# A change to a kernel

A Trainium2 kernel in raw Bass. Each change is traced through the code before it is run; then its result is given, and at the end why.

## The inputs

From the reference program:

~~~python
D_MODEL = 1024
BATCH = 1
SEQ = 256
DEPTH = 1
DEC_BATCH = 1
DEC_SEQ = 64
PAST_LEN = 512
CHUNK = 64
Q_BLOCK = 128
FOX_HD = 64
FOX_HEADS = (D_MODEL // 2) // FOX_HD
FOX_W = FOX_HEADS * FOX_HD
DIFF_HD = 64
DIFF_HEADS = (D_MODEL // 2) // (2 * DIFF_HD)
DIFF_W = DIFF_HEADS * 2 * DIFF_HD
MIX_WIDTH = FOX_W + DIFF_W
OFF_FQ = 0
OFF_FK = OFF_FQ + FOX_W
OFF_FV = OFF_FK + FOX_W
OFF_FF = OFF_FV + FOX_W
OFF_DQ = OFF_FF + FOX_HEADS
OFF_DK = OFF_DQ + DIFF_W
OFF_DV = OFF_DK + DIFF_W
IN_COLS = OFF_DV + DIFF_W
NUM_BUCKETS = 32
MAX_DISTANCE = 128
N_EXPERTS = 32
TOP_K = 4
D_FF = D_MODEL
SWIGLU_LIMIT = 7.0
SWIGLU_ALPHA = 1.702
PLE_DIM = 256
NORM_EPS = 1e-6
SUBLN_EPS = 1e-5
NEG_INF = -1e30
FORGET_BIAS_INIT = 2.0
kernel_name = "fox_diff_hybrid_moe_stream_step"
_drawn_inputs = setup_inputs
def setup_inputs(seed: int = 0) -> dict:
    key = jax.random.key(seed)
    ks = iter(jax.random.split(key, 40))
    f32 = jnp.float32
    def nrm(shape, scale=1.0):
        return jax.random.normal(next(ks), shape, f32) * scale
    inp = {}
    inp["x_prompt"] = nrm((BATCH, SEQ, D_MODEL))
    inp["x_sample"] = nrm((DEC_BATCH, DEC_SEQ, D_MODEL))
    inp["p_prompt"] = nrm((DEPTH, BATCH, SEQ, PLE_DIM))
    inp["p_sample"] = nrm((DEPTH, DEC_BATCH, DEC_SEQ, PLE_DIM))
    inp["cache_fox_k"] = nrm((DEPTH, DEC_BATCH, PAST_LEN, FOX_HEADS, FOX_HD))
    inp["cache_fox_v"] = nrm((DEPTH, DEC_BATCH, PAST_LEN, FOX_HEADS, FOX_HD))
    inp["cache_fox_logf"] = jax.nn.log_sigmoid(FORGET_BIAS_INIT + nrm((DEPTH, DEC_BATCH, PAST_LEN, FOX_HEADS)))
    inp["cache_diff_k"] = nrm((DEPTH, DEC_BATCH, PAST_LEN, DIFF_HEADS, 2, DIFF_HD))
    inp["cache_diff_v"] = nrm((DEPTH, DEC_BATCH, PAST_LEN, DIFF_HEADS, 2 * DIFF_HD))
    inp["g_mix"] = 1.0 + nrm((DEPTH, D_MODEL), 0.02)
    inp["w_in"] = nrm((DEPTH, D_MODEL, IN_COLS), D_MODEL ** -0.5)
    inp["b_forget"] = FORGET_BIAS_INIT + nrm((DEPTH, FOX_HEADS), 0.1)
    inp["diff_lambda"] = nrm((DEPTH, 4, DIFF_HD), 0.1)
    inp["diff_subln_g"] = 1.0 + nrm((DEPTH, 2 * DIFF_HD), 0.02)
    inp["rel_bias_table"] = nrm((NUM_BUCKETS, DIFF_HEADS), 0.1)
    inp["w_o"] = nrm((DEPTH, MIX_WIDTH, D_MODEL), MIX_WIDTH ** -0.5)
    inp["g_ffn"] = 1.0 + nrm((DEPTH, D_MODEL), 0.02)
    inp["w_router"] = nrm((DEPTH, D_MODEL, N_EXPERTS), D_MODEL ** -0.5)
    inp["b_router"] = nrm((DEPTH, N_EXPERTS), 0.01)
    inp["w_gate"] = nrm((DEPTH, N_EXPERTS, D_MODEL, D_FF), D_MODEL ** -0.5)
    inp["b_gate"] = nrm((DEPTH, N_EXPERTS, D_FF), 0.01)
    inp["w_up"] = nrm((DEPTH, N_EXPERTS, D_MODEL, D_FF), D_MODEL ** -0.5)
    inp["b_up"] = nrm((DEPTH, N_EXPERTS, D_FF), 0.01)
    inp["w_down"] = nrm((DEPTH, N_EXPERTS, D_FF, D_MODEL), D_FF ** -0.5)
    inp["b_down"] = nrm((DEPTH, N_EXPERTS, D_MODEL), 0.01)
    inp["g_ple"] = 1.0 + nrm((DEPTH, D_MODEL), 0.02)
    inp["w_ple_gate"] = nrm((DEPTH, D_MODEL, D_MODEL), D_MODEL ** -0.5)
    inp["w_ple_proj"] = nrm((DEPTH, PLE_DIM, D_MODEL), PLE_DIM ** -0.5)
    inp["g_final"] = 1.0 + nrm((D_MODEL,), 0.02)
    return inp
def setup_inputs(seed=0):
    import zlib
    import numpy as np
    out = dict(_drawn_inputs(seed))
    spreads = {}
    factors = {'b_gate': 8.0, 'b_up': 8.0, 'b_down': 8.0, 'g_ple': 44.966, 'g_final': 7.454}
    for name, (base, spread) in spreads.items():
        noise = np.random.default_rng([zlib.crc32(name.encode()), seed]).standard_normal(out[name].shape)
        drawn = base * np.exp(spread * noise) if base else spread * noise
        out[name] = jnp.asarray(drawn.astype(out[name].dtype))
    for name, factor in factors.items():
        out[name] = (out[name] * factor).astype(out[name].dtype)
    return out
~~~

## The kernel

This version passes the check below. Parts that the changes do not touch are left out, as marked.

~~~python
# ... lines 1 to 4 stand in the diff
from concourse import mybir
F32 = mybir.dt.float32
I32 = mybir.dt.int32
U32 = mybir.dt.uint32
ALU = mybir.AluOpType
ACT = mybir.ActivationFunctionType
AXX = mybir.AxisListType.X
P = 128
D = 1024
DC = D // P
SEQ, DEC, PAST = 256, 64, 512
NTOK = SEQ + DEC
ROWS = [128, 128, 64]
COL = [64, 192, 0]
NT = 3
FH, HD = 8, 64
DH = 4
GW = 512
# ... lines 23 to 27 left out
EPS, SUB_EPS = 1e-6, 1e-5
# ... lines 29 to 31 left out
KEYS = PAST + NTOK
SLOTS = 64
RUNS = NTOK // SLOTS
EXTRA = NTOK * TOPK // (SLOTS + 1) + 1
ITEMS = NE + EXTRA
COLS = ITEMS + 2
FAR = 4096
# ... lines 39 to 44 stand in the diff
BW = 640
def t5_ranges():
    nb, me = NB // 2, NB // 4
    rels = list(range(-(PAST + P - 1), P))
# ... lines 49 to 59 left out
def build(nc, A, O):
    ctx = ExitStack()
    with ctx:
        def sb(name, shape, dt=F32):
            return ctx.enter_context(nc.sbuf_tensor(name, shape, dt))
        def sem(name):
            return ctx.enter_context(nc.semaphore(name))
        ps = ctx.enter_context(nc.psum_tensor("ps", [P, 8, 512], F32))
        psf = ps[:, :, :].rearrange("p b n -> p (b n)")
        ring = sb("ring", [P, RING, DC * 512])
        early = sb("early", [P, 2, DC * 512])
        X = sb("X", [P, NT, D])
        H = sb("H", [P, NT, D])
        hT = sb("hT", [P, DC, NTOK])
        area = sb("area", [P, 9216])
        def piece(slot):
            return ring[:, slot, :].rearrange("p (c n) -> p c n", c=DC)
        qT = [area[:, x * 1280:(x + 1) * 1280].rearrange("p (m n) -> p m n", m=4) for x in range(2)]
        kT = [area[:, 2560 + x * 3328:2560 + (x + 1) * 3328].rearrange("p (m n) -> p m n", m=4) for x in range(2)]
        kcache = [ring[:, 5, x * 2048:(x + 1) * 2048].rearrange("p (t n) -> p t n", t=4) for x in range(2)]
        vnew = [ring[:, 5, x * 1536:(x + 1) * 1536].rearrange("p (t n) -> p t n", t=3) for x in range(2)]
        vcache = [early[:, 0, x * 2048:(x + 1) * 2048].rearrange("p (t n) -> p t n", t=4) for x in range(2)]
        relb = early[:, 1, 0:4 * BW].rearrange("p (h n) -> p h n", h=4)
        o = 4 * BW
        upto = early[:, 1, o:o + 576]
# ... lines 85 to 88 left out
        S = ring[:, 1, 0:4 * SW].rearrange("p (b n) -> p b n", b=4)
        PTs = ring[:, 2, 0:1408].rearrange("p (b n) -> p b n", b=2)
        logs = ring[:, 2, 1408:1408 + 2 * KEYS].rearrange("p (b n) -> p b n", b=2)
        krow = [ring[:, 0, x * 1536:(x + 1) * 1536].rearrange("p (t n) -> p t n", t=3) for x in range(2)]
        CT = ring[0:FH, 5, 3072:3072 + KEYS]
# ... lines 94 to 125 left out
        ident = sb("ident", [P, P])
        below = sb("below", [P, P])
        ones = sb("ones", [P, P])
# ... lines 129 to 134 left out
        subg = sb("subg", [P, P])
        z = sb("z", [P, 4, NT * FH])
        LF = sb("LF", [P, NT, FH])
        LC = sb("LC", [P, 4, FH])
        cq = sb("cq", [P, NT, FH])
# ... lines 140 to 142 left out
        ssd = sb("ssd", [P, NT, DH])
        mx = sb("mx", [P, 16, NT])
        rs = sb("rs", [P, 16, NT])
# ... lines 146 to 155 left out
        rowi = sb("rowi", [P, 1], U32)
        far = sb("far", [P, 1])
# ... lines 158 to 165 stand in the diff
        pT = ring[:, 2, 2048:2688].rearrange("p (c n) -> p c n", c=2)
        prow = ring[:, 3, 0:768].rearrange("p (t n) -> p t n", t=NT)
        gfin = ring[:, 3, 768:1792]
        tsig = ring[:, 3, 1792:2816]
        Yg = [v.rearrange("p (k n) -> p k n", n=D) for v in (ring[:, 4, :], ring[:, 5, :], area[:, 0:TOPK * D])]
        yscr = nc.dram_tensor("expert_rows", [NTOK * TOPK * 2, GW], F32, kind="Internal").ap()
        cscr = nc.dram_tensor("running_logs", [FH, KEYS], F32, kind="Internal").ap()
        rvec = nc.dram_tensor("rel_vector", [DH, 768], F32, kind="Internal").ap()
# ... lines 174 to 182 stand in the diff
        gT_ps, gT_sb = sem("gT_ps"), sem("gT_sb")
        hT_ps, hT_sb = sem("hT_ps"), sem("hT_sb")
        kc_ps, kc_sb = sem("kc_ps"), sem("kc_sb")
        ff_ps, zabs, lse, lf_ok = sem("ff_ps"), sem("zabs"), sem("lse"), sem("lf_ok")
        ct_ps, ct_sb = sem("ct_ps"), sem("ct_sb")
        u_ps, u_sb = sem("u_ps"), sem("u_sb")
        kr_ps, kr_sb = sem("kr_ps"), sem("kr_sb")
        s_ps, s_sb, exp_ok, prob_ok = sem("s_ps"), sem("s_sb"), sem("exp_ok"), sem("prob_ok")
        pt_ps, pt_sb, o_ps, o_sb = sem("pt_ps"), sem("pt_sb"), sem("o_ps"), sem("o_sb")
        sub_ss, sub_rstd, mixed_ok = sem("sub_ss"), sem("sub_rstd"), sem("mixed_ok")
# ... lines 193 to 196 left out
        items_ok, scatter_turn = sem("items_ok"), sem("scatter_turn")
        wst = [sem(f"wst{i}") for i in range(RING)]
        piece_used = sem("piece_used")
        pick_ok, sel_ok, rows_ps, rows_sb, rownum_ok = [sem(n) for n in ("pick_ok", "sel_ok", "rows_ps", "rows_sb", "rownum_ok")]
        tokT_ps, tok_ok, actT_ps, actT_ok = [sem(n) for n in ("tokT_ps", "tok_ok", "actT_ps", "actT_ok")]
        g_sb, sig_ok, up_sb, act_ok = sem("g_sb"), sem("sig_ok"), sem("up_sb"), sem("act_ok")
        y_sb, rowi_ok, y_dma, yrow_free = sem("y_sb"), sem("rowi_ok"), sem("y_dma"), sem("yrow_free")
        pair_ok, need_ok, rank_ps, table_ps = sem("pair_ok"), sem("need_ok"), sem("rank_ps"), sem("table_ps")
        tail_in = [sem(f"tail_in{i}") for i in range(3)]
# ... lines 206 to 223 stand in the diff
        wexp = [A[n][0].rearrange("e (h p c) n -> e h p c n", h=2, c=QC) for n in ("w_gate", "w_up", "w_down")]
        UNITS = [(1, u // 2, u % 2) for u in range(8)] + [(0, h // 2, h % 2) for h in range(8)]
# ... lines 226 to 233 stand in the diff
        def item(i, d=0):
            return (i[0], i[1] + d)
# ... lines 236 to 241 left out
        def down(tile, n):
            return tile[n * SLOTS:(n + 1) * SLOTS, :]
        @block.sync
        def _(sp):
            sp.dma_start(X[:, 0:2, :], A["x_prompt"][0].rearrange("(t p) n -> p t n", p=P)).then_inc(x_in, 16)
            sp.dma_start(X[0:DEC, 2, :], A["x_sample"][0]).then_inc(x_in, 16)
            for x, n in enumerate(("cache_fox_k", "cache_diff_k")):
# ... lines 249 to 284 stand in the diff
            sp.wait_ge(o_ps, NO)
            for s in (1, 2, 5):
                load(0, s)
            for r, nm in enumerate(("b_gate", "b_up", "b_down")):
# ... lines 289 to 316 left out
        def _(pool):
            g = nc.gpsimd
            n = 0
            def link(ins):
                nonlocal n
                n += 1
                ins.then_inc(pool_seq, 1)
                pool.wait_ge(pool_seq, n)
# ... lines 325 to 338 left out
            def power(tile, width, scale, eps, src_sem, src_n, dst_sem):
                pool.wait_ge(src_sem, src_n)
                link(g.tensor_scalar(tile, tile, scale, eps, ALU.mult, ALU.add))
                g.tensor_tensor(tile, tile, half[0:tile.shape[0], 0:width], ALU.pow).then_inc(dst_sem, 1)
# ... lines 343 to 347 left out
            link(g.memset(zvec, 0.0))
            link(g.memset(bvec, 0.0))
            pool.wait_ge(tab_in, 16)
            ranges, first = t5_ranges()
# ... lines 352 to 362 stand in the diff
                g.dma_start(O[nm + "_s"][0, 0], vnew[x][0:DEC, 2, :]).then_inc(out_dma, 16)
            pool.wait_ge(kr_sb, 16)
# ... lines 365 to 373 stand in the diff
            g.iota(tok4[:, :], [[TOPK * P, NT]], base=TOPK - FAR, channel_multiplier=TOPK, allow_small_or_imprecise_dtypes=True)
            link(g.iota(iota_x, [[1, EXTRA]], base=0, channel_multiplier=0, allow_small_or_imprecise_dtypes=True))
# ... lines 376 to 407 left out
        def _(act_e):
            s = nc.scalar
            n = 0
            def link(ins):
                nonlocal n
                n += 1
                ins.then_inc(act_seq, 1)
                act_e.wait_ge(act_seq, n)
# ... lines 416 to 431 left out
            s.dma_start(subg[:, :], A["diff_subln_g"].to_broadcast([P, P])).then_inc(small_in, 16)
            s.dma_start(br[:, :], A["b_router"].to_broadcast([P, NE])).then_inc(small_in, 16)
            s.dma_start(gE[:, :, :], A["g_ffn"][0].rearrange("(h p c) -> p h c", h=2, c=QC)).then_inc(small_in, 16)
            s.dma_start(wr[:, :, :], A["w_router"][0].rearrange("(c p) n -> p c n", p=P)).then_inc(small_in, 16)
            act_e.wait_ge(gT_sb, 1)
            evac_T(0, 0)
            act_e.wait_ge(zabs, 1)
            act_e.wait_ge(consts, 2)
# ... lines 440 to 459 stand in the diff
            def evac_PT(i):
                act_e.wait_ge(pt_ps, i + 1)
                if i >= 2:
                    act_e.wait_ge(o_ps, i - 1)
                s.activation(PTs[:, i % 2, 0:384], ps[:, 4, 0:384], ACT.Copy)
                s.activation(PTs[:, i % 2, 384:640], ps[:, 5, 0:256], ACT.Copy)
                s.activation(PTs[0:64, i % 2, 640:704], ps[0:64, 5, 256:320], ACT.Copy).then_inc(pt_sb, 1)
            def evac_O(i):
                act_e.wait_ge(o_ps, i + 1)
                w, c0 = (P, GW + i * P) if i < DH else (HD, (i - DH) * HD)
# ... lines 470 to 493 stand in the diff
            for t in range(NT):
                act_e.wait_ge(x1_ok, 2 * (t + 1))
                squares(1, t)
            for t in range(NT):
                r = ROWS[t]
                act_e.wait_ge(top_ok, t + 1)
                s.activation(w4[0:r, t, :], top[0:r, t, 0:TOPK], ACT.Exp, bias=wsum[0:r, 0, t:t + 1],
                             accum_out=wsum[0:r, 1, t:t + 1]).then_inc(w_exp, 1)
            def token_rows(i):
                act_e.wait_ge(rows_ps, lin(i, 1, 1))
                s.activation(tok_rows, ps[:, ROWS_BANK, :], ACT.Copy).then_inc(rows_sb, 1)
# ... lines 505 to 516 stand in the diff
            n1 = act_e.value_load(cnti[0:1, 0:1], min_val=NE - 1, max_val=ITEMS - 1)
            with act_e.Fori(0, n1) as j:
                trip((j, 1))
            act_e.wait_ge(pT_ps, 1)
            s.activation(pT, psf[:, 0:1024].rearrange("p (c n) -> p c n", c=2)[:, :, 0:NTOK], ACT.Copy).then_inc(pT_sb, 1)
            for t in range(NT):
                r = ROWS[t]
                act_e.wait_ge(pj_ps, t + 1)
# ... lines 525 to 548 left out
        def _(pe):
            T = nc.tensor
            def mm(out, lhsT, rhs, first, last):
                return T.matmul(out, lhsT, rhs, start=first, stop=last)
# ... lines 553 to 572 left out
            pe.wait_ge(kc_sb, 7)
# ... lines 574 to 578 left out
            def cumsums():
                pe.wait_ge(lf_ok, 1)
# ... lines 581 to 628 stand in the diff
                    key0 = {0: PAST + DEC, 1: PAST + DEC, 2: 0}[t]
                    cuts = [lo] + ([512] if lo < 512 < hi else []) + [hi]
                    for a0, a1 in zip(cuts, cuts[1:]):
# ... lines 632 to 640 stand in the diff
                    pe.wait_ge(pt_sb, i)
                B = S[:, OUTS[i][0] % 4, :]
                for j in range(3):
                    T.transpose(ps[:, 4, j * P:(j + 1) * P], B[:, j * P:(j + 1) * P], ident[:, :])
                for j in range(4):
                    T.transpose(ps[:, 5, j * DEC:(j + 1) * DEC], B[0:DEC, 384 + j * P:384 + (j + 1) * P], ident[0:DEC, 0:DEC])
                T.transpose(ps[0:DEC, 5, 4 * DEC:5 * DEC], B[0:DEC, 896:960], ident[0:DEC, 0:DEC]).then_inc(pt_ps, 1)
# ... lines 648 to 656 stand in the diff
                mm(ps[:, b, P:P + w], PT[:, 2 * P:3 * P], vnew[x][:, 1, c0:c0 + w], False, True)
                for j in range(4):
                    mm(ps[0:DEC, b, 2 * P:2 * P + w], PT[:, 384 + j * DEC:384 + (j + 1) * DEC], vcache[x][:, j, c0:c0 + w], j == 0, False)
# ... lines 660 to 706 stand in the diff
                r = ROWS[t]
                pe.wait_ge(rows_ok, NT + t + 1)
# ... lines 709 to 713 left out
            def logits(t):
                r = ROWS[t]
                pe.wait_ge(hn_sb, t + 1)
                pe.wait_ge(x1_ok, t + 1)
                for c in range(DC):
# ... lines 719 to 726 stand in the diff
            normed_to_T(0)
            project_out(1, 1)
# ... lines 729 to 745 left out
            def gather(i):
                pe.wait_ge(pick_ok, lin(i, 1, 1))
                for t in range(NT):
                    r = ROWS[t]
                    for n in range(2):
                        mm(down(ps[:, ROWS_BANK, :], n), pick[0:r, t, :], H[0:r, t, n * GW:(n + 1) * GW], t == 0, t == NT - 1)
                for t in range(NT):
                    r = ROWS[t]
                    for n in range(2):
                        last = mm(down(ps[:, NUM_BANK, 0:1], n), pick[0:r, t, :], slotc[0:r, t:t + 1], t == 0, t == NT - 1)
                last.then_inc(rows_ps, 1)
# ... lines 757 to 760 left out
            def tokens(i):
                pe.wait_ge(rows_sb, lin(i, 1, 1))
                columns_of(tok_rows, TOK_BANK).then_inc(tokT_ps, 1)
            def bias(r, b):
# ... lines 765 to 773 left out
            def trip(i):
# ... lines 775 to 779 left out
                bias(1, U_BANK)
                product(i, 2, tokT, U_BANK)
                product(i, 3, tokT, U_BANK)
# ... lines 783 to 795 stand in the diff
            mm(ps[0:1, TAB_BANK, 101:102], need, ones[:, 0:1], True, True).then_inc(rank_ps, 1)
            tokens(FIRST)
            pe.wait_ge(pair_ok, 1)
            mm(ps[0:1, TAB_BANK, 128:128 + EXTRA], eid, pairs, True, True)
            mm(ps[:, TAB_BANK, 160:160 + EXTRA], pair_of, pairs, True, True).then_inc(table_ps, 1)
# ... lines 801 to 845 left out
        def _(dve):
            V = nc.vector
            n = 0
            def link(ins):
                nonlocal n
                n += 1
                ins.then_inc(dve_seq, 1)
                dve.wait_ge(dve_seq, n)
# ... lines 854 to 873 left out
            V.scalar_tensor_tensor(z[:, 1, :], z[:, 0, :], -1.0, z[:, 0, :], ALU.mult, ALU.max).then_inc(zabs, 1)
            dve.wait_ge(lse, 1)
            V.scalar_tensor_tensor(LF[:, :, :].rearrange("p t h -> p (t h)"), z[:, 0, :], 0.0, z[:, 3, :], ALU.min, ALU.subtract).then_inc(lf_ok, 1)
            for i in range(2):
                ins = V.tensor_tensor(dlam[:, 128 * i:128 * i + 64], dlam[:, 128 * i:128 * i + 64], dlam[:, 128 * i + 64:128 * i + 128], ALU.mult)
# ... lines 879 to 888 stand in the diff
            link(V.tensor_scalar(subg[:, :], subg[:, :], 1.0 - LAMBDA_INIT, None, ALU.mult))
            dve.wait_ge(rel_in, 16)
            link(V.memset(relb[0:CHUNK, :, 576:640], NEG))
            def new_key_rows():
                for g8 in range(8):
# ... lines 894 to 901 stand in the diff
                if u >= 4:
                    dve.wait_ge(pt_ps, OUT_OF[u - 4] + 1)
                o = 512 * score_bank(u)
                h = u - 2 * DH
                if x == 0:
                    dve.wait_ge(logs_in[h % 2], 16 * (h // 2 + 1))
                for t in range(NT):
                    r = ROWS[t]
                    src, dst = psf[0:r, o + SC[t][0]:o + SC[t][1]], S[0:r, u % 4, SC[t][0]:SC[t][1]]
                    if x == 1:
                        ins = V.tensor_tensor(dst, src, relb[0:r, m, BC[t][0]:BC[t][1]], ALU.add)
                    else:
                        k0 = 0 if t == 2 else PAST + DEC
# ... lines 915 to 931 left out
            def weights(i):
                us = OUTS[i]
                dve.wait_ge(exp_ok, us[-1] + 1)
                for u in us:
                    for t in range(NT):
                        r = ROWS[t]
                        ins = V.reciprocal(ri[0:r, u, t:t + 1], rs[0:r, u, t:t + 1])
                if len(us) == 1:
                    ins.then_inc(prob_ok, 1)
                    return
                link(ins)
                for t in range(NT):
                    r = ROWS[t]
                    ins = V.scalar_tensor_tensor(cc[0:r, i, t:t + 1], rs[0:r, us[0], t:t + 1], lam[0:r, 1:2], ri[0:r, us[1], t:t + 1], ALU.mult, ALU.mult)
                link(ins)
                for t in range(NT):
                    r = ROWS[t]
# ... lines 949 to 977 stand in the diff
                src = ps[0:r, 2 * t + h, :] if t < 2 else down(ps[:, 4, :], h)
                V.tensor_tensor(X[0:r, t, h * GW:(h + 1) * GW], src, X[0:r, t, h * GW:(h + 1) * GW], ALU.add).then_inc(x1_ok, 1)
            def normed_T(t):
                r = ROWS[t]
                dve.wait_ge(hn_ps, t + 1)
                V.tensor_tensor(hT[:, :, COL[t]:COL[t] + r], psf[:, 6 * 512:8 * 512].rearrange("p (c n) -> p c n", n=P)[:, :, 0:r],
                                gT[:, 8:16].unsqueeze(2).to_broadcast([P, DC, r]), ALU.mult).then_inc(hn_sb, 1)
# ... lines 985 to 1143 left out
    arrays, ins, outs = {}, {}, {}
# ... lines 1145 to 1147 left out
        ins[name] = nc.dram_tensor("in_" + name, arr.shape, F32, kind="ExternalInput").ap()
    for name, shape in _OUTS:
        outs[name] = nc.dram_tensor("out_" + name, shape, F32, kind="ExternalOutput").ap()
# ... lines 1151 to 1159 left out
~~~

## The check

Each version is built for the chip and then run in the instruction-level simulator with its race detector on. The run must end, and the outputs must be finite and agree with the reference within bounds. A version can fail by a data race, a semaphore race, a deadlock, NaN or inf, wrong values, a read of memory that it has not written, or a refusal by the build. The simulator fills memory that was never written with NaN and refuses most reads of bytes that still belong to an earlier tile. The race detector takes semaphore waits and drains, with what follows from them, as order. Queue order serves between TensorE's matmuls and transposes, except in the row-tile case below; on another engine it does not order a compute instruction's write after an earlier compute instruction's read, whatever the distance. It also counts as data races, when nothing orders them, two engines on one PSUM bank and 32-partition quadrant, reads included; two matmuls from different row tiles of one tiling mode into one bank and quadrant; and two Pool instructions in which different Q7 cores both read or both write the same 16 partitions, the cores being counted from each operand's start partition. A wait on an engine's compute instruction covers its earlier compute instructions. Most reads of SBUF or PSUM bytes last written under another tensor's name are refused, padding included.

## Change 1, to the kernel above

~~~diff
--- before.py
+++ after.py
@@ -1,4 +1,5 @@
 from contextlib import ExitStack
+import itertools
 import math
 import numpy as np
 import concourse.bass as bass
@@ -39,6 +40,7 @@
 RING = 6
 PPI = 6
 QC = 4
+CHUNK_SLOTS = 8
 SC = [(0, 128), (128, 384), (384, 960)]
 SW = 960
 BC = [(512, 640), (384, 640), (0, 576)]
@@ -158,8 +160,12 @@
         gE = sb("gE", [P, 2, QC])
         itemtab = sb("itemtab", [1, COLS], I32)
         cnti = sb("cnti", [1, 1], I32)
-        bvec = area[0:DH, 0:768]
-        zvec = area[0:DH, 768:1536]
+        bvec = ring[0:DH, 2, 3072:3840]
+        zvec = ring[0:DH, 1, 0:768]
+        squares_of = ring[:, 2, 3072:4096].rearrange("p (t n) -> p t n", t=2)
+        chunks = ring[:, 3:5, :].rearrange("p b n -> p (b n)")
+        wv = piece(0)
+        wout = [piece(3), piece(4)]
         wple = early[:, :, :].rearrange("p b n -> p (b n)").rearrange("p (c n) -> p c n", c=DC)
         ple = ring[:, 0, 0:NT * D].rearrange("p (t n) -> p t n", t=NT)
         wproj = ring[:, 2, 0:2048].rearrange("p (c n) -> p c n", c=2)
@@ -174,9 +180,9 @@
         rscr = nc.dram_tensor("rel_by_distance", [DH, P, 769], F32, kind="Internal").ap()
         x_in, g_in, small_in, kc_in, vc_in, ff_in, tab_in = [sem(n) for n in ("x_in", "g_in", "small_in", "kc_in", "vc_in", "ff_in", "tab_in")]
         bias_in, rel_out, rel_rows, rel_in, out_dma = [sem(n) for n in ("bias_in", "rel_out", "rel_rows", "rel_in", "out_dma")]
-        wpre = [sem(f"wpre{i}") for i in range(8)]
+        wqk = [sem(f"wqk{i}") for i in range(CHUNK_SLOTS)]
+        wv_in, wout_in = sem("wv_in"), sem("wout_in")
         consts = sem("consts")
-        relvec = sem("relvec")
         logs_out, logs_in = sem("logs_out"), [sem("logs_in0"), sem("logs_in1")]
         dve_seq, act_seq, pool_seq = sem("dve_seq"), sem("act_seq"), sem("pool_seq")
         sumsq, rstd_ok, rows_ok = sem("sumsq"), sem("rstd_ok"), sem("rows_ok")
@@ -206,18 +212,32 @@
         yg = [sem(f"yg{i}") for i in range(NT)]
         x2_ok, pT_ps, pT_sb, pj_ps, pj_sb, gt_ps, tg_ok, x3_ok = [sem(n) for n in ("x2_ok", "pT_ps", "pT_sb", "pj_ps", "pj_sb", "gt_ps", "tg_ok", "x3_ok")]
         block = ctx.enter_context(nc.Block())
-        PRE_SLOT = [0, 1, 2, 3, 4, 0, 3, 4]
         OFF_D = OFF_FF + FH
-        PRE_COL = [OFF_D, OFF_D + GW, OFF_D + 2 * GW, 0, GW, 2 * GW]
-        GROUPS = [4, 8, 11, 15, 19, 22]
-        PRODUCTS = [(pc, m) for pc, kind in enumerate("qkvqkv") for m in range(3 if kind == "v" else 4)]
-        FILL = [1, 1, 2, 1, 2, 1, 2, 1]
-        FILLED = [GROUPS[2] + sum(FILL[:u]) for u in range(len(FILL) + 1)]
+        OFF = {(1, "q"): OFF_D, (1, "k"): OFF_D + GW, (1, "v"): OFF_D + 2 * GW, (0, "q"): 0, (0, "k"): GW, (0, "v"): 2 * GW}
+        PRODUCTS = [(1, "q", 0), (1, "k", 0),
+                    (1, "q", 1), (1, "k", 1), (1, "v", 0), (1, "v", 1), (1, "v", 2),
+                    (1, "q", 2), (1, "k", 2),
+                    (1, "q", 3), (1, "k", 3), (0, "v", 0),
+                    (0, "q", 0), (0, "k", 0), (0, "v", 1),
+                    (0, "v", 2), (0, "q", 1), (0, "k", 1),
+                    (0, "q", 2), (0, "k", 2),
+                    (0, "q", 3), (0, "k", 3)]
+        BEFORE, EARLY = 2, 7
+        FILL = [5, 2, 3, 3, 3, 2, 2, 0, 0]
+        FILLED = [BEFORE + sum(FILL[:p]) for p in range(len(FILL) + 1)]
         assert FILLED[-1] == len(PRODUCTS)
+        CHUNKS = [i for i, (x, kind, m) in enumerate(PRODUCTS) if kind != "v"]
         def product_bank(i):
-            return i % 6 if i < GROUPS[2] else 2 + i % 2
+            return (4, 7, 4, 7, 5, 6, 4)[i] if i < EARLY else 7
+        def bank_before(i):
+            return max([k for k in range(i) if product_bank(k) == product_bank(i)], default=None)
+        def chunk(k):
+            o = (k % CHUNK_SLOTS) * DC * P
+            return chunks[:, o:o + DC * P].rearrange("p (c n) -> p c n", c=DC)
+        def out_bank(i):
+            return 6 + (i % 2 if i >= 8 else 0)
         def score_bank(u):
-            return 2 * (u % 2) if u >= len(FILL) else 0
+            return 2 * (u % 2)
         OUT_PRE = 10 * 16
         w_in = A["w_in"][0].rearrange("(c p) n -> p c n", p=P)
         w_o = A["w_o"][0].rearrange("(c p) n -> p c n", p=P)
@@ -226,8 +246,9 @@
         OUTS = [(2 * i, 2 * i + 1) for i in range(DH)] + [(8 + h,) for h in range(FH)]
         OUT_OF = {u: i for i, us in enumerate(OUTS) for u in us}
         NU, NO = len(UNITS), len(OUTS)
-        def ends(u):
-            return OUT_OF[u] if 0 <= u < NU and OUTS[OUT_OF[u]][-1] == u else None
+        PAIRS = NU // 2
+        def outs_of(p):
+            return [i for i, us in enumerate(OUTS) if 0 <= p < PAIRS and us[0] // 2 == p]
         def lin(i, m, a=0):
             reg, c = i
             return c * m + a if reg is None else reg * m + (c * m + a)
@@ -249,36 +270,43 @@
                 sp.dma_start(kcache[x], A[n].rearrange(RE[n], p=P)).then_inc(kc_in, 16)
             sp.dma_start(wff[:, :, :], w_in[:, :, OFF_FF:OFF_FF + FH]).then_inc(ff_in, 16)
             sp.dma_start(LC[:, :, :], A["cache_fox_logf"][0, 0].rearrange("(t p) h -> p t h", p=P)).then_inc(ff_in, 16)
-            def load_pre(i):
-                src = w_in[:, :, PRE_COL[i]:PRE_COL[i] + GW] if i < 6 else w_o[:, :, (i - 6) * GW:(i - 5) * GW]
-                sp.dma_start(piece(PRE_SLOT[i]), src).then_inc(wpre[i], 16)
-            for i in range(5):
-                load_pre(i)
+            def load_chunk(k):
+                x, kind, m = PRODUCTS[CHUNKS[k]]
+                o = OFF[x, kind] + m * P
+                sp.dma_start(chunk(k), w_in[:, :, o:o + P]).then_inc(wqk[k % CHUNK_SLOTS], 16)
+            def load_values(x):
+                sp.dma_start(wv, w_in[:, :, OFF[x, "v"]:OFF[x, "v"] + GW]).then_inc(wv_in, 16)
+            for k in range(4):
+                load_chunk(k)
+            load_values(1)
+            for k in range(4, CHUNK_SLOTS):
+                load_chunk(k)
             for x, n in enumerate(("cache_fox_v", "cache_diff_v")):
                 sp.dma_start(vcache[x], A[n].rearrange(RE[n], p=P)).then_inc(vc_in, 16)
-            sp.wait_ge(relvec, 1)
-            sp.dma_start(rvec[:, :], bvec).then_inc(rel_out, 16)
-            sp.wait_ge(rel_out, 16)
-            rows = rvec.unsqueeze(0).to_broadcast([P, DH, 768])
-            sp.dma_start(rscr.rearrange("h p n -> p h n")[:, :, 0:768], rows).then_inc(rel_rows, 16)
-            sp.wait_ge(rel_rows, 16)
-            skew = bass.AP(rscr.tensor, P - 1, [[768, P], [769 * P, DH], [1, BW]])
-            sp.dma_start(relb, skew).then_inc(rel_in, 16)
-            for i in range(5, 8):
-                sp.wait_ge(u_ps, GROUPS[(0, 3, 4)[i - 5]])
-                load_pre(i)
             def load(e, s):
                 src = wexp[s // 2][bass.ds(e, 1), s % 2].rearrange("a p c n -> (a p) c n") if not isinstance(e, int) else wexp[s // 2][e, s % 2]
                 sp.dma_start(ring[:, s, :].rearrange("p (c n) -> p c n", c=QC), src).then_inc(wst[s], 16)
             def wait_used(i, s):
                 sp.wait_ge(piece_used, lin(i, PPI, s + 1))
+            def load_logs(h):
+                if h >= 2:
+                    sp.wait_ge(s_sb, 2 * DH + h - 1)
+                sp.dma_start(logs[:, h % 2, :], cscr[h:h + 1, :].to_broadcast([P, KEYS])).then_inc(logs_in[h % 2], 16)
             sp.wait_ge(ct_sb, 1)
             sp.dma_start(cscr[:, :], CT).then_inc(logs_out, 16)
             sp.wait_ge(logs_out, 16)
-            for h in range(FH):
-                if h >= 2:
-                    sp.wait_ge(s_sb, 2 * DH + h - 1)
-                sp.dma_start(logs[:, h % 2, :], cscr[h:h + 1, :].to_broadcast([P, KEYS])).then_inc(logs_in[h % 2], 16)
+            load_logs(0)
+            load_logs(1)
+            sp.wait_ge(u_ps, EARLY)
+            load_values(0)
+            for k in range(CHUNK_SLOTS, len(CHUNKS)):
+                sp.wait_ge(u_ps, CHUNKS[k - CHUNK_SLOTS] + 1)
+                load_chunk(k)
+            for h in range(2, FH):
+                load_logs(h)
+            sp.wait_ge(u_ps, len(PRODUCTS))
+            for h in range(2):
+                sp.dma_start(wout[h], w_o[:, :, h * GW:(h + 1) * GW]).then_inc(wout_in, 16)
             sp.wait_ge(out_dma, OUT_PRE)
             load(0, 0)
             sp.wait_ge(mixed_ok, 1)
@@ -352,11 +380,19 @@
             for b, lo, hi in ranges:
                 lo, hi = lo - first, hi - first + 1
                 last = g.tensor_scalar(bvec[:, lo:hi], zvec[:, lo:hi], tabT[:, b:b + 1], None, ALU.add)
-            last.then_inc(relvec, 1)
+            link(last)
+            g.dma_start(rvec[:, :], bvec).then_inc(rel_out, 16)
+            pool.wait_ge(rel_out, 16)
+            g.dma_start(rscr.rearrange("h p n -> p h n")[:, :, 0:768], rvec.unsqueeze(0).to_broadcast([P, DH, 768])).then_inc(rel_rows, 16)
+            pool.wait_ge(rel_rows, 16)
+            skew = bass.AP(rscr.tensor, P - 1, [[768, P], [769 * P, DH], [1, BW]])
+            g.dma_start(relb, skew).then_inc(rel_in, 16)
             pool.wait_ge(lf_ok, 1)
             g.dma_start(O["logf_p"][0, 0].rearrange("(t p) n -> p t n", p=P), LF[:, 0:2, :]).then_inc(out_dma, 16)
             g.dma_start(O["logf_s"][0, 0], LF[0:DEC, 2, :]).then_inc(out_dma, 16)
-            pool.wait_ge(u_ps, GROUPS[2])
+            for t in range(NT):
+                r = ROWS[t]
+                power(ssd[0:r, t, :], DH, 1.0 / P, SUB_EPS, sub_ss, t + 1, sub_rstd)
             pool.wait_ge(u_sb, 22)
             for x, nm in ((0, "fv"), (1, "dv")):
                 g.dma_start(O[nm + "_p"][0, 0].rearrange("(t p) h -> p t h", p=P), vnew[x][:, 0:2, :]).then_inc(out_dma, 16)
@@ -365,9 +401,6 @@
             for x, nm in ((0, "fk"), (1, "dk")):
                 g.dma_start(O[nm + "_p"][0, 0].rearrange("(t p) h -> p t h", p=P), krow[x][:, 0:2, :]).then_inc(out_dma, 16)
                 g.dma_start(O[nm + "_s"][0, 0], krow[x][0:DEC, 2, :]).then_inc(out_dma, 16)
-            for t in range(NT):
-                r = ROWS[t]
-                power(ssd[0:r, t, :], DH, 1.0 / P, SUB_EPS, sub_ss, t + 1, sub_rstd)
             pool.wait_ge(o_sb, NO)
             g.iota(iota_s, [[1, SLOTS]], base=0, channel_multiplier=0, allow_small_or_imprecise_dtypes=True)
             g.iota(iota_e, [[1, NE]], base=0, channel_multiplier=0, allow_small_or_imprecise_dtypes=True)
@@ -440,20 +473,20 @@
             link(s.activation(z[:, 2, :], z[:, 1, :], ACT.Exp, scale=-1.0))
             s.activation(z[:, 3, :], z[:, 2, :], ACT.Ln, bias=ones[:, 0:1]).then_inc(lse, 1)
             def evac_product(i):
-                pc, m = PRODUCTS[i]
-                x, kind = 1 - pc // 3, "qkv"[pc % 3]
+                x, kind, m = PRODUCTS[i]
                 act_e.wait_ge(u_ps, i + 1)
                 b = product_bank(i)
                 if kind == "q":
-                    if i == 0:
-                        act_e.wait_ge(rel_out, 16)
                     ins = s.activation(qT[x][:, m, :], ps[:, b, 0:NTOK], ACT.Copy, scale=SCALE)
                 elif kind == "k":
                     ins = s.activation(kT[x][:, m, PAST:KEYS], ps[:, b, 0:NTOK], ACT.Copy)
+                elif m < 2:
+                    ins = s.activation(vnew[x][:, m, :], ps[:, b, :], ACT.Copy)
                 else:
-                    ins = s.activation(vnew[x][0:ROWS[m], m, :], ps[0:ROWS[m], b, :], ACT.Copy)
+                    for n in range(2):
+                        ins = s.activation(vnew[x][0:DEC, m, n * 256:(n + 1) * 256], down(ps[:, b, 0:256], n), ACT.Copy)
                 ins.then_inc(u_sb, 1)
-            for i in range(GROUPS[2]):
+            for i in range(BEFORE):
                 evac_product(i)
             act_e.wait_ge(zabs, 2)
             s.activation(lam[:, 2:4], lam[:, 0:2], ACT.Exp).then_inc(lse, 1)
@@ -470,24 +503,34 @@
                 for t in range(NT):
                     r = ROWS[t]
                     u = OUTS[i][0]
-                    last = s.activation(H[0:r, t, c0:c0 + w], ps[0:r, 6 + i % 2, t * P:t * P + w], ACT.Copy,
+                    last = s.activation(H[0:r, t, c0:c0 + w], ps[0:r, out_bank(i), t * P:t * P + w], ACT.Copy,
                                         scale=ri[0:r, u, t:t + 1])
                 last.then_inc(o_sb, 1)
-            for u in range(NU + 4):
-                if u < NU:
-                    act_e.wait_ge(s_sb, u + 1)
-                    for t in range(NT):
-                        r = ROWS[t]
-                        v = S[0:r, u % 4, SC[t][0]:SC[t][1]]
-                        last = s.activation(v, v, ACT.Exp, bias=mx[0:r, u, t:t + 1], accum_out=rs[0:r, u, t:t + 1])
-                    last.then_inc(exp_ok, 1)
-                if ends(u - 2) is not None:
-                    evac_PT(ends(u - 2))
-                if ends(u - 3) is not None:
-                    evac_O(ends(u - 3))
-                if u < len(FILL):
-                    for i in range(FILLED[u], FILLED[u + 1]):
+            def exponents(u):
+                act_e.wait_ge(s_sb, u + 1)
+                for t in range(NT):
+                    r = ROWS[t]
+                    v = S[0:r, u % 4, SC[t][0]:SC[t][1]]
+                    last = s.activation(v, v, ACT.Exp, bias=mx[0:r, u, t:t + 1], accum_out=rs[0:r, u, t:t + 1])
+                last.then_inc(exp_ok, 1)
+            for p in range(PAIRS + 1):
+                fills = iter(range(FILLED[p], FILLED[p + 1]))
+                outs = outs_of(p - 1)
+                for i in itertools.islice(fills, 1):
+                    evac_product(i)
+                if p < PAIRS:
+                    exponents(2 * p)
+                if not outs:
+                    exponents(1)
+                for j, o in enumerate(outs):
+                    evac_PT(o)
+                    if j == 0 and p < PAIRS:
+                        exponents(2 * p + 1)
+                    for i in itertools.islice(fills, 1):
                         evac_product(i)
+                    evac_O(o)
+                for i in fills:
+                    evac_product(i)
             for j, c in enumerate((4, 5, 6, 7, 0, 1, 2, 3)):
                 act_e.wait_ge(hT_ps, DC + j + 1)
                 s.activation(hT[:, c, :], ps[:, c, 0:NTOK], ACT.Copy).then_inc(hT_sb, 1)
@@ -505,12 +548,12 @@
             def trip(i):
                 act_e.wait_ge(g_sb, lin(i, 1, 1))
                 s.activation(sig, gate, ACT.Sigmoid, scale=ALPHA).then_inc(sig_ok, 1)
+                token_rows(item(i, 1))
                 act_e.wait_ge(actT_ps, lin(i, 1, 1))
                 s.activation(actT.rearrange("p c n s -> p (c n s)"), ps[:, ACT_BANK, :], ACT.Copy).then_inc(actT_ok, 1)
                 act_e.wait_ge(yrow_free, lin(i, 1, 1))
                 act_e.wait_ge(piece_used, lin(i, PPI, 6))
                 s.activation(yrow, ps[:, Y_BANK, :], ACT.Copy).then_inc(y_sb, 1)
-                token_rows(item(i, 1))
             token_rows(FIRST)
             trip(FIRST)
             act_e.wait_ge(items_ok, 1)
@@ -581,48 +624,49 @@
                 pe.wait_ge(consts, 2)
                 pe.wait_ge(kc_sb, 8)
                 for i in range(4):
-                    mm(ps[0:FH, 6, i * P:PAST], LC[:, i, :], upto[:, 0:PAST - i * P], i == 0, i == 3)
+                    mm(ps[0:FH, 5, i * P:PAST], LC[:, i, :], upto[:, 0:PAST - i * P], i == 0, i == 3)
                 for i in range(4):
-                    mm(ps[0:FH, 7, 0:DEC], LC[:, i, :], ones[:, 0:DEC], i == 0, False)
-                mm(ps[0:FH, 7, 0:DEC], LF[0:DEC, 2, :], upto[0:DEC, 0:DEC], False, True)
-                mm(ps[0:FH, 7, DEC:DEC + SEQ], LF[:, 0, :], upto[:, 0:SEQ], True, False)
-                mm(ps[0:FH, 7, DEC + P:DEC + SEQ], LF[:, 1, :], upto[:, 0:P], False, True)
+                    mm(ps[0:FH, 6, 0:DEC], LC[:, i, :], ones[:, 0:DEC], i == 0, False)
+                mm(ps[0:FH, 6, 0:DEC], LF[0:DEC, 2, :], upto[0:DEC, 0:DEC], False, True)
+                mm(ps[0:FH, 6, DEC:DEC + SEQ], LF[:, 0, :], upto[:, 0:SEQ], True, False)
+                mm(ps[0:FH, 6, DEC + P:DEC + SEQ], LF[:, 1, :], upto[:, 0:P], False, True)
                 q = NTOK
-                mm(ps[:, 7, q:q + FH], upto[:, 0:P], LF[:, 0, :], True, True)
-                mm(ps[:, 7, q + FH:q + 2 * FH], ones[:, :], LF[:, 0, :], True, False)
-                mm(ps[:, 7, q + FH:q + 2 * FH], upto[:, 0:P], LF[:, 1, :], False, True)
+                mm(ps[:, 6, q:q + FH], upto[:, 0:P], LF[:, 0, :], True, True)
+                mm(ps[:, 6, q + FH:q + 2 * FH], ones[:, :], LF[:, 0, :], True, False)
+                mm(ps[:, 6, q + FH:q + 2 * FH], upto[:, 0:P], LF[:, 1, :], False, True)
                 for i in range(4):
-                    mm(ps[0:DEC, 7, q + 2 * FH:q + 3 * FH], ones[:, 0:DEC], LC[:, i, :], i == 0, False)
-                mm(ps[0:DEC, 7, q + 2 * FH:q + 3 * FH], upto[0:DEC, 0:DEC], LF[0:DEC, 2, :], False, True).then_inc(ct_ps, 1)
+                    mm(ps[0:DEC, 6, q + 2 * FH:q + 3 * FH], ones[:, 0:DEC], LC[:, i, :], i == 0, False)
+                mm(ps[0:DEC, 6, q + 2 * FH:q + 3 * FH], upto[0:DEC, 0:DEC], LF[0:DEC, 2, :], False, True).then_inc(ct_ps, 1)
             def project(i):
-                pc, m = PRODUCTS[i]
-                if i == 0 or PRODUCTS[i - 1][0] != pc:
-                    pe.wait_ge(wpre[pc], 16)
-                W = piece(PRE_SLOT[pc])
-                if i < 6:
-                    pe.wait_ge(kc_sb, i + 1)
-                elif i < GROUPS[2]:
-                    pe.wait_ge(u_sb, i - 5)
+                x, kind, m = PRODUCTS[i]
+                b = product_bank(i)
+                if kind == "v":
+                    pe.wait_ge(wv_in, 16 * (2 - x))
                 else:
-                    pe.wait_ge(u_sb, max(i - 1, GROUPS[2]))
-                b = product_bank(i)
+                    k = CHUNKS.index(i)
+                    pe.wait_ge(wqk[k % CHUNK_SLOTS], 16 * (k // CHUNK_SLOTS + 1))
+                if bank_before(i) is not None:
+                    pe.wait_ge(u_sb, bank_before(i) + 1)
+                elif b in (5, 6):
+                    pe.wait_ge(ct_sb, 1)
                 for c in range(DC):
-                    if pc % 3 == 2:
-                        r = ROWS[m]
-                        last = mm(ps[0:r, b, :], hT[:, c, COL[m]:COL[m] + r], W[:, c, :], c == 0, c == DC - 1)
+                    if kind != "v":
+                        last = mm(ps[:, b, 0:NTOK], chunk(k)[:, c, :], hT[:, c, :], c == 0, c == DC - 1)
+                    elif m < 2:
+                        last = mm(ps[:, b, :], hT[:, c, COL[m]:COL[m] + P], wv[:, c, :], c == 0, c == DC - 1)
                     else:
-                        last = mm(ps[:, b, 0:NTOK], W[:, c, m * P:(m + 1) * P], hT[:, c, :], c == 0, c == DC - 1)
+                        for n in range(2):
+                            last = mm(down(ps[:, b, 0:256], n), hT[:, c, 0:DEC], wv[:, c, n * 256:(n + 1) * 256], c == 0, c == DC - 1)
                 last.then_inc(u_ps, 1)
-            for i in range(GROUPS[2]):
+            pe.wait_ge(kc_sb, 8)
+            for i in range(BEFORE):
                 project(i)
-                if i + 1 == GROUPS[0]:
-                    cumsums()
-            def scores(u):
-                x, m, hb = UNITS[u]
-                pb = 64 * hb
-                if u > 0:
-                    pe.wait_ge(s_sb, u if u <= len(FILL) else u - 1)
-                o = 512 * score_bank(u)
+            cumsums()
+            def scores(p):
+                x, m, hb = UNITS[2 * p]
+                pe.wait_ge(u_sb, PRODUCTS.index((x, "k", m)) + 1)
+                if p > 0:
+                    pe.wait_ge(s_sb, 2 * p)
                 parts = []
                 for t in range(NT):
                     lo, hi = SC[t]
@@ -632,9 +676,11 @@
                         parts.append((t, a0, a1, key0 + a0 - lo))
                 for n, (t, a0, a1, k0) in enumerate(parts):
                     r = ROWS[t]
-                    out = psf[0:r, o + a0:o + a1]
-                    last = mm(out, qT[x][pb:pb + HD, m, COL[t]:COL[t] + r], kT[x][pb:pb + HD, m, k0:k0 + a1 - a0], True, True)
-                last.then_inc(s_ps, 1)
+                    for hb in range(2):
+                        pb, o = 64 * hb, 512 * score_bank(hb)
+                        last = mm(psf[0:r, o + a0:o + a1], qT[x][pb:pb + HD, m, COL[t]:COL[t] + r], kT[x][pb:pb + HD, m, k0:k0 + a1 - a0], True, True)
+                        if n == len(parts) - 1:
+                            last.then_inc(s_ps, 1)
             def transpose_probs(i):
                 pe.wait_ge(prob_ok, i + 1)
                 if i >= 1:
@@ -648,9 +694,11 @@
             def values(i):
                 x, w, c0 = (1, P, i * P) if i < DH else (0, HD, (i - DH) * HD)
                 pe.wait_ge(pt_sb, i + 1)
-                if i >= 2:
-                    pe.wait_ge(o_sb, i - 1)
-                b = 6 + i % 2
+                b = out_bank(i)
+                if i == 9:
+                    pe.wait_ge(u_sb, len(PRODUCTS))
+                elif i > 0:
+                    pe.wait_ge(o_sb, i - 1 if i > 9 else i)
                 PT = PTs[:, i % 2, :]
                 mm(ps[:, b, 0:w], PT[:, 0:P], vnew[x][:, 0, c0:c0 + w], True, True)
                 mm(ps[:, b, P:P + w], PT[:, P:2 * P], vnew[x][:, 0, c0:c0 + w], True, False)
@@ -660,47 +708,46 @@
                 mm(ps[0:DEC, b, 2 * P:2 * P + w], PT[0:DEC, 640:704], vnew[x][0:DEC, 2, c0:c0 + w], False, True).then_inc(o_ps, 1)
             def new_key_rows():
                 pe.wait_ge(u_sb, len(PRODUCTS))
+                pe.wait_ge(s_sb, NU)
                 for g8 in range(8):
                     x, m = g8 // 4, g8 % 4
-                    if g8 >= 2:
-                        pe.wait_ge(kr_sb, 2 * (g8 - 1))
+                    if g8 >= 4:
+                        pe.wait_ge(kr_sb, 2 * (g8 - 3))
                     for t in range(NT):
                         r = ROWS[t]
-                        last = T.transpose(ps[0:r, 2 + g8 % 2, t * P:(t + 1) * P], kT[x][:, m, PAST + COL[t]:PAST + COL[t] + r], ident[:, :])
+                        last = T.transpose(ps[0:r, g8 % 4, t * P:(t + 1) * P], kT[x][:, m, PAST + COL[t]:PAST + COL[t] + r], ident[:, :])
                     last.then_inc(kr_ps, 1)
-            pe.wait_ge(u_sb, GROUPS[1])
-            for u in range(NU + 3):
-                if u < NU:
-                    if u == len(FILL):
-                        pe.wait_ge(u_sb, len(PRODUCTS))
-                    if u == len(FILL) + 1:
-                        pe.wait_ge(kr_sb, 16)
-                    scores(u)
-                if u == 2:
-                    pe.wait_ge(u_sb, GROUPS[2])
+            for p in range(PAIRS + 1):
+                if p < PAIRS:
+                    scores(p)
+                if p == 1:
+                    pe.wait_ge(u_sb, EARLY)
                     pe.wait_ge(ct_sb, 1)
                     pe.wait_ge(vc_in, 32)
-                if u == len(FILL):
+                fills = iter(range(FILLED[p], FILLED[p + 1]))
+                for i in itertools.islice(fills, 1):
+                    project(i)
+                for o in outs_of(p - 1):
+                    transpose_probs(o)
+                    for i in itertools.islice(fills, 1):
+                        project(i)
+                    values(o)
+                for i in fills:
+                    project(i)
+                if p == PAIRS - 1:
                     new_key_rows()
-                if ends(u - 3) is not None:
-                    values(ends(u - 3))
-                if ends(u - 2) is not None:
-                    transpose_probs(ends(u - 2))
-                if u < len(FILL):
-                    for i in range(FILLED[u], FILLED[u + 1]):
-                        project(i)
             pe.wait_ge(o_sb, NO)
             pe.wait_ge(mixed_ok, 1)
             rows_to_T(1, (4, 5, 6, 7, 0, 1, 2, 3), lambda c: None)
             def project_out(t, h):
                 r = ROWS[t]
                 for c in range(DC):
-                    last = mm(ps[0:r, 2 * t + h, :], hT[:, c, COL[t]:COL[t] + r], piece(PRE_SLOT[6 + h])[:, c, :], c == 0, c == DC - 1)
+                    last = mm(ps[0:r, 2 * t + h, :], hT[:, c, COL[t]:COL[t] + r], wout[h][:, c, :], c == 0, c == DC - 1)
                 last.then_inc(wo_ps, 1)
             def project_out_sample():
                 for c in range(DC):
                     for h in range(2):
-                        last = mm(down(ps[:, 4, :], h), hT[:, c, 0:DEC], piece(PRE_SLOT[6 + h])[:, c, :], c == 0, c == DC - 1)
+                        last = mm(down(ps[:, 4, :], h), hT[:, c, 0:DEC], wout[h][:, c, :], c == 0, c == DC - 1)
                         if c == DC - 1:
                             last.then_inc(wo_ps, 1)
             def normed_to_T(t):
@@ -719,8 +766,7 @@
                     last = mm(ps[0:r, t, 0:NE], hT[:, c, COL[t]:COL[t] + r], wr[:, c, :], c == 0, c == DC - 1)
                 last.then_inc(lg_ps, 1)
             pe.wait_ge(hT_sb, 2 * DC)
-            pe.wait_ge(wpre[6], 16)
-            pe.wait_ge(wpre[7], 16)
+            pe.wait_ge(wout_in, 32)
             project_out(0, 0)
             project_out(0, 1)
             project_out(1, 0)
@@ -783,13 +829,13 @@
                 if i is not FIRST:
                     pe.wait_ge(y_sb, lin(i, 1))
                 bias(2, Y_BANK)
+                gather(item(i, 1))
                 pe.wait_ge(act_ok, lin(i, 1, 1))
                 columns_of(act, ACT_BANK).then_inc(actT_ps, 1)
+                tokens(item(i, 1))
                 pe.wait_ge(actT_ok, lin(i, 1, 1))
                 product(i, 4, actT, Y_BANK)
                 product(i, 5, actT, Y_BANK)
-                gather(item(i, 1))
-                tokens(item(i, 1))
             gather(FIRST)
             pe.wait_ge(need_ok, 1)
             mm(ps[:, TAB_BANK, 100:101], below[:, :], need, True, True)
@@ -879,10 +925,10 @@
             link(ins)
             V.tensor_reduce(lam[:, 0:2], dlam.rearrange("p (a n) -> p a n", a=2)[:, :, 0:64], AXX, ALU.add).then_inc(zabs, 1)
             dve.wait_ge(ct_ps, 1)
-            V.tensor_copy(CT[:, 0:PAST], ps[0:FH, 6, :])
-            V.tensor_copy(CT[:, PAST:KEYS], ps[0:FH, 7, 0:NTOK])
-            V.tensor_copy(cq[:, 0:2, :].rearrange("p t h -> p (t h)"), ps[:, 7, NTOK:NTOK + 2 * FH])
-            V.tensor_copy(cq[0:DEC, 2, :], ps[0:DEC, 7, NTOK + 2 * FH:NTOK + 3 * FH]).then_inc(ct_sb, 1)
+            V.tensor_copy(CT[:, 0:PAST], ps[0:FH, 5, :])
+            V.tensor_copy(CT[:, PAST:KEYS], ps[0:FH, 6, 0:NTOK])
+            V.tensor_copy(cq[:, 0:2, :].rearrange("p t h -> p (t h)"), ps[:, 6, NTOK:NTOK + 2 * FH])
+            V.tensor_copy(cq[0:DEC, 2, :], ps[0:DEC, 6, NTOK + 2 * FH:NTOK + 3 * FH]).then_inc(ct_sb, 1)
             dve.wait_ge(lse, 2)
             link(V.tensor_tensor(lam[:, 0:1], lam[:, 3:4], lam[:, 2:3], ALU.subtract))
             link(V.tensor_scalar(lam[:, 1:2], lam[:, 0:1], -LAMBDA_INIT, None, ALU.add))
@@ -894,8 +940,8 @@
                     x, m = g8 // 4, g8 % 4
                     dve.wait_ge(kr_ps, g8 + 1)
                     V.tensor_copy(krow[x][:, 0:2, m * P:(m + 1) * P],
-                                  ps[:, 2 + g8 % 2, 0:2 * P].rearrange("p (t n) -> p t n", t=2)).then_inc(kr_sb, 1)
-                    V.tensor_copy(krow[x][0:DEC, 2, m * P:(m + 1) * P], ps[0:DEC, 2 + g8 % 2, 2 * P:3 * P]).then_inc(kr_sb, 1)
+                                  ps[:, g8 % 4, 0:2 * P].rearrange("p (t n) -> p t n", t=2)).then_inc(kr_sb, 1)
+                    V.tensor_copy(krow[x][0:DEC, 2, m * P:(m + 1) * P], ps[0:DEC, g8 % 4, 2 * P:3 * P]).then_inc(kr_sb, 1)
             def scores(u):
                 x, m, hb = UNITS[u]
                 dve.wait_ge(s_ps, u + 1)
@@ -949,29 +995,31 @@
                     c = slice(*SC[t])
                     ins = V.scalar_tensor_tensor(S[0:r, us[0] % 4, c], S[0:r, us[1] % 4, c], cc[0:r, i, t:t + 1], S[0:r, us[0] % 4, c], ALU.mult, ALU.add)
                 ins.then_inc(prob_ok, 1)
-            for u in range(NU + 1):
-                if u < NU:
-                    scores(u)
-                if u == len(FILL):
-                    new_key_rows()
-                if ends(u - 1) is not None:
-                    weights(ends(u - 1))
-                if u == 13:
+            for p in range(PAIRS):
+                scores(2 * p)
+                scores(2 * p + 1)
+                for o in outs_of(p):
+                    weights(o)
+                if p == 5:
                     dve.wait_ge(o_sb, DH)
+                    for t in range(NT):
+                        r = ROWS[t]
+                        if t == 2:
+                            dve.wait_ge(sub_ss, 1)
+                        for hh in range(DH):
+                            v = H[0:r, t, GW + hh * P:GW + (hh + 1) * P]
+                            ins = V.scalar_tensor_tensor(squares_of[0:r, t % 2, hh * P:(hh + 1) * P], v, 1.0, v, ALU.mult, ALU.mult,
+                                                         accum_out=ssd[0:r, t, hh:hh + 1])
+                        ins.then_inc(sub_ss, 1)
+                if p == 6:
+                    dve.wait_ge(sub_rstd, NT)
                     for t in range(NT):
                         r = ROWS[t]
                         for hh in range(DH):
                             v = H[0:r, t, GW + hh * P:GW + (hh + 1) * P]
-                            ins = V.scalar_tensor_tensor(hT[0:r, 2 * t + hh // 2, hh % 2 * P:(hh % 2 + 1) * P], v, 1.0, v, ALU.mult, ALU.mult,
-                                                         accum_out=ssd[0:r, t, hh:hh + 1])
-                        ins.then_inc(sub_ss, 1)
-            dve.wait_ge(sub_rstd, NT)
-            for t in range(NT):
-                r = ROWS[t]
-                for hh in range(DH):
-                    v = H[0:r, t, GW + hh * P:GW + (hh + 1) * P]
-                    ins = V.scalar_tensor_tensor(v, v, ssd[0:r, t, hh:hh + 1], subg[0:r, :], ALU.mult, ALU.mult)
-            ins.then_inc(mixed_ok, 1)
+                            ins = V.scalar_tensor_tensor(v, v, ssd[0:r, t, hh:hh + 1], subg[0:r, :], ALU.mult, ALU.mult)
+                    ins.then_inc(mixed_ok, 1)
+            new_key_rows()
             def add_out(t, h):
                 r = ROWS[t]
                 dve.wait_ge(wo_ps, 2 * t + h + 1)
~~~

### Trace

1. The diff, hunk by hunk.
 - Import of itertools; `CHUNK_SLOTS = 8`.
 - `bvec` and `zvec` move from `area` to ring slots 2 and 1. New views: `squares_of`, `chunks` (slots 3 and 4), `wv` (slot 0), `wout` (slots 3 and 4).
 - Semaphores `wqk[8]`, `wv_in` and `wout_in` replace `wpre` and `relvec`.
 - New product order, banks (4 to 7) and FILL; `out_bank`, `score_bank`, `outs_of`.
 - SP: chunk loads, value loads, log loads and `wout` loads are rescheduled.
 - Pool: the three rel DMAs move here, and `power` moves ahead of the v and k output DMAs.
 - ACT: pair loop; `token_rows` is earlier in `trip`.
 - PE: cumsum banks 5 and 6, pair scores, key rows through four banks, a new main loop, and an earlier `gather`/`tokens`.
 - DVE: CT from banks 5 and 6, key rows from `g8 % 4`, squares at p 5, the subln product and `mixed_ok` at p 6, `new_key_rows` after the loop.

2. Ring regions. `chunks` is 8192 floats, so eight chunks of 1024. Slot 2 holds PTs 0 to 1408, logs to 3072, squares 3072 to 4096; `bvec` lies at 3072 to 3840. Does DVE overwrite `bvec` or `zvec` too early? `link(last)` precedes the rvec DMA, Pool waits `rel_out`, and DVE waits `rel_in, 16` before S or squares are written. That chain closes both.

3. Chunk reuse. Non-value products are 0,1,2,3,7,8,9,10,12,13,16 to 21, sixteen in all. Chunk 8 (product 12) waits `u_ps` 1; chunk 15 (product 21) waits `u_ps` CHUNKS[7]+1 = 11. Each is the reader of the same slot. `wv` is reloaded after `u_ps` 7, when products 4, 5 and 6 have read it; PE then waits `wv_in` 32. `wout` follows `u_ps` 22. No increment can be mistaken for another.

4. Fill counts. FILLED is 2,7,9,12,15,18,20,22,22,22. Scores of p=0 need `u_sb` 2, p=1 need 4, p=2 need 9, p=3 need 11, p=4 need 14, p=7 need 22; each is within FILLED[p]. Bank 7 products each wait for the previous evacuation.
 - First trips on ACT: evac 2, exp 0, exp 1, evac 3 to 6. PE at p=1 needs `u_sb` 7, then projects 7, transposes 0, projects 8, values 0. ACT matches: evac 7, exp 2, PT 0, exp 3, evac 8, O 0.
 - Middle, p=5: project 18, transpose 4, project 19, values 4, transpose 5, values 5; ACT has the same order.
 - DVE `scores(12)` waits `pt_ps` 5, which PE reached at p=5. No cycle appears.

5. Do bank reuses among products, cumsums and outputs hold? Products 4 and 5 wait `ct_sb` before banks 5 and 6. PE at p=1 waits `u_sb` 7 before transposes into 4 and 5 and values into 6. `values(9)`, first on bank 7, waits `u_sb` 22; `values(10)` waits `o_sb` 9, the evacuation of output 8 from bank 6. The values read `vnew[0]` from p=5, where scores waited `u_sb` 18, past products 11, 14 and 15. These close.

6. Row tiles in scores. hb 0 uses partitions 0 to 63 into banks 0 and 1; hb 1 uses 64 to 127 into banks 2 and 3. The Trainium skill says that different row tiles may not write one bank at once; the banks here are apart.

7. Sample values: `down(ps[:, b, 0:256], n)` puts column halves on partitions 0 to 63 and 64 to 127, and ACT copies both to `vnew[x][0:DEC, 2, ...]`. All 512 columns are written; these are column tiles, not row tiles.

8. Subln. DVE at p=5 waits `o_sb` 4; ACT evacuated output 3 at its p=4. Squares alternate two places and t=2 waits `sub_ss` 1. Pool's `power` then raises `sub_rstd` to 3, which DVE awaits at p=6, with DVE's earlier reads of H covered through `sub_ss`. Later `evac_O` writes columns 0 to 511 only. This closes, but `ins.then_inc(mixed_ok, 1)` now fires at p=6, before the scores and weights of p=7 and before `new_key_rows()`.

9. What did `mixed_ok` protect? SP loads slots 1, 2 and 5 after `mixed_ok` and `o_ps` 16. DVE reads logs for units 14 and 15 after `mixed_ok`, but outputs 14 and 15 need `prob_ok`, so `o_ps` 16 covers those. Slot 0 waits `out_dma` 160, which is 2 + 4 + 4 DMAs, the last four after `kr_sb` 16. SP is safe.

10. The PE side: `pe.wait_ge(o_sb, NO)`, `pe.wait_ge(mixed_ok, 1)`, then `rows_to_T(1, (4, 5, 6, 7, 0, 1, 2, 3), lambda c: None)`. Are DVE's key-row reads of banks 0 to 3 finished by then?
 - PE key rows: g8 0 to 3 fill banks 0 to 3; g8 4 to 7 refill them after `kr_sb` 2, 4, 6, 8. Thus the last `kr_sb` value awaited is 8, which covers DVE's copies of groups 0 to 3 only.
 - DVE's copies of groups 4 to 7 raise `kr_sb` from 8 to 16. The removed loop held `pe.wait_ge(kr_sb, 16)`, and the old `mixed_ok` also came after DVE's key rows; both are gone.
 - The other waits ahead of `rows_to_T`: `prob_ok` 15 and 16 come from DVE weights at p=7, ahead of its `new_key_rows`. `o_sb` 16 comes from ACT, whose printed waits in this stretch are on `s_sb`, `pt_ps`, `o_ps`, `u_ps`, none after groups 4 to 7. Pool waits `kr_sb` 16, and its successor `out_dma` reaches SP, not PE ahead of this point.

11. Does the body of `rows_to_T` supply the wait? Its lines are left out. The callback passed is `lambda c: None`, so the call contributes none, and ACT's matching loop reads `ps[:, c, 0:NTOK]` for c = 4 to 7, 0 to 3, which shows banks 0 to 3 are rewritten. The transposes into banks 0 to 3 thus have no printed order after `V.tensor_copy(krow[x][...], ps[:, g8 % 4, ...])` of groups 4 to 7. The Trainium skill's PSUM page makes engine pairs on one bank and quadrant a collision and asks for semaphores by bank. That two outputs normally intervene in time is no order to the detector.

12. Remaining: in `trip`, PE's `gather` of the next item precedes `actT`, and ACT's `token_rows` follows `sig`. `tok_rows` is rewritten after `rows_ps`, which PE raises after the earlier `tokens`. DVE's place for `pick_ok` and the bank constants are left out; nothing printed forms a cycle.

13. Weighing: loads, fills, products and subln close by waits. The unordered pair is PE's transposes into banks 0 to 3 against DVE's last four key-row copies, and it exists on every schedule. The forecast is a data race reported by the detector; an unseen wait in `rows_to_T` is the only doubt of weight.

Verdict before the run: it fails with a data race (chance of passing: 10 in 100).

### Result

The version failed with a data race.

~~~text
PsumBankConflict: PSUM bank conflict (core 0): PE WRITE(ps) and the earlier DVE READ(ps) both use PSUM bank 0, partitions 0-31, and nothing orders them: the earlier instruction is DVE instruction #304 and engine PE is only synchronized with DVE instructions through #302.
Prior Instruction I-2458 : DVE TensorCopy out=[dt.float32@ring_set+2560:[[24576, 64], [1, 128]]] in=[dt.float32@ps_set+256:[[4096, 64], [1, 128]]]  update:S[kr_sb]++1
Current Instruction I-1560 :  PE Matmult out=[dt.float32@ps_set+64:[[4096, 128], [1, 128]]] in=[dt.float32@ident_set:[[128, 128], [1, 128]], dt.float32@H_set:[[3072, 128], [1, 128]]] start_tensor_calc=True stop_tensor_calc=True is_transpose=True tile_size=(128, 128) tile_position=(0, 0) 
~~~

## Trying a fix

Steps 10 and 11 found this. DVE #304 is the sample-row copy of g8 4, reading bank 0; PE I-1560 is a `rows_to_T` transpose of H into that bank. PE's knowledge ends at #302, the copy that raised `kr_sb` to 8, so `kr_sb` 16 must be awaited.

~~~diff
--- before.py
+++ after.py
@@ -739,4 +739,5 @@
             pe.wait_ge(o_sb, NO)
             pe.wait_ge(mixed_ok, 1)
+            pe.wait_ge(kr_sb, 16)
             rows_to_T(1, (4, 5, 6, 7, 0, 1, 2, 3), lambda c: None)
             def project_out(t, h):
~~~

Eight groups raise `kr_sb` twice each, so 16 covers all DVE reads of banks 0 to 3. No cycle forms: DVE's copies need only `kr_ps`, which PE has raised to 8 before this wait. The early `mixed_ok` stays. The main doubt is a second fault behind this one, likely in `trip`, where `gather` now waits `pick_ok` before `act_ok` and DVE's order is left out. Chance of passing: 82 in 100.

The patched version passed the check.

The run confirms the wait under the check; the patched version was not run on a chip. It cures the fault and keeps the early `mixed_ok`. The transposes into banks 4 to 7, first in the list, now also wait, an overlap given up. "DVE's copies need only `kr_ps`" is too narrow: DVE must first finish the weights of p = 7, and PE has already awaited their `prob_ok`. The doubt about `trip` guessed at left-out lines.

## Why change 1 failed

The deciding rule is the check's, and on the Trainium skill's PSUM page: two engines on one bank and quadrant need an order, reads included. The chip does not arbitrate, so an overlap there raises an error and spoils data. In the kernel before, DVE copied the key rows inside its loop, ahead of `mixed_ok`, and PE also held `pe.wait_ge(kr_sb, 16)` before later scores; the change lost both orders. Whether the two would meet in time was not run.

The trace in hindsight. The forecast was right, by the real cause, and step 10 decided it. Step 13 is false in "DVE's last four key-row copies": groups 4 to 7 have two copies each, so eight copies. Steps 9 and 10 also miscount the outputs: `OUTS` has 4 + 8 = 12 entries, so `NO` is 12, and units 14 and 15 belong to outputs 10 and 11. Thus "`o_ps` 16", "outputs 14 and 15", "`prob_ok` 15 and 16" and "`o_sb` 16" should read 12, 10 and 11, 11 and 12, and 12; the order argued there is unchanged. Step 11 rested on the left-out body of `rows_to_T`; the failing run settles that no wait which PE passes before the transpose into bank 0 covers DVE #304. Step 12 touched left-out lines for `pick_ok` and the bank constants; the patched version, which differs by one wait, shows no fault there under the check.

To carry over. When a completion signal such as `mixed_ok` is moved ahead of other work on its engine, list each engine that relied on it for that work, and check that another order still covers the work. Here the work was the last PSUM reads of banks that PE then rewrites, and a wait for their full count restores the order.
